# A change to a kernel

A Trainium2 kernel in raw Bass. Each change is traced through the code before it is run; then its result is given, and at the end why.

## The inputs

From the reference program:

~~~python
D_MODEL = 1024
BATCH = 1
SEQ = 512
DEPTH = 1
D_CONV = D_MODEL
CONV_A_WIDTH = 31
D_RNN = 1536
N_RNN_HEADS = 16
RNN_HEAD_DIM = D_RNN // N_RNN_HEADS
CONV_B_WIDTH = 4
LRU_C = 8.0
D_FF = 4 * D_MODEL
EPS = 1e-6
SPLITS = (D_CONV, D_CONV, D_RNN, D_RNN, D_MODEL, D_MODEL)
D_IN = sum(SPLITS)
DEPTH_2 = 2
N_A_LAYERS = DEPTH_2 // 2
N_B_LAYERS = DEPTH_2 - N_A_LAYERS
HGRN_EXPAND = 128
HGRN_HEADS = D_MODEL // HGRN_EXPAND
HGRN_DK = HGRN_EXPAND
HGRN_DV = D_MODEL // HGRN_HEADS
HGRN_CHUNK = 64
MLA_HEADS = 16
MLA_NOPE = 128
MLA_ROPE = 64
MLA_V = 128
MLA_Q_LORA = 256
MLA_KV_LORA = 256
ROPE_THETA = 10000.0
QBLOCK = 128
D_FF_2 = 4 * D_MODEL
_drawn_inputs = setup_inputs
def setup_inputs(seed=0):
    out = dict(first_inputs(seed))
    for name, value in second_inputs(seed + 1).items():
        if name != "x":
            out[name + "_2"] = value
    return out
def setup_inputs(seed=0):
    import zlib
    import numpy as np
    out = dict(_drawn_inputs(seed))
    spreads = {}
    factors = {'g_mix': 4.281,
     'conv_a_b': 2.858,
     'ln_g': 5.279,
     'ln_b': 6.024,
     'b_rg_a': 8.0,
     'b_rg_x': 8.0,
     'g_mlp': 2.754,
     'hgrn_norm_2': 3.411,
     'hgrn_g_norm_2': 4.615,
     'mla_norm_2': 8.0,
     'mla_q_norm_2': 8.0,
     'kv_in_norm_2': 8.0,
     'kv_norm_2': 8.0,
     'final_norm_2': 8.806,
     'mlp_norm_2': 3.877}
    for name, (base, spread) in spreads.items():
        noise = np.random.default_rng([zlib.crc32(name.encode()), seed]).standard_normal(out[name].shape)
        drawn = base * np.exp(spread * noise) if base else spread * noise
        out[name] = __import__('jax').numpy.asarray(drawn.astype(out[name].dtype))
    for name, factor in factors.items():
        out[name] = (out[name] * factor).astype(out[name].dtype)
    return out
~~~

## The kernel

This version passes the check below. Parts that the changes do not touch are left out, as marked.

~~~python
from contextlib import ExitStack
import numpy as np
import concourse.bass as bass
from concourse import mybir
P = 128
T = 512
TB = T // P
D = 1024
KD = D // P
D_RNN = 1536
RT = D_RNN // P
TAPS_A = 31
# ... lines 13 to 19 left out
SCALE = float(NOPE + ROPE) ** -0.5
# ... lines 21 to 53 left out
def build_program(nc, a, out):
    ctx = ExitStack()
    with ctx:
        top = [nc.sbuf_base + (-nc.sbuf_base) % 32]
        def place(name, shape, dt, at=None):
# ... lines 59 to 63 left out
        def sem(name):
            return ctx.enter_context(nc.semaphore(name))
        raw, _ = place("raw", [P, 2, 2048], F32)
        w_hi, _ = place("w_hi", [P, 2, 2048], F32R)
        w_lo, _ = place("w_lo", [P, 2, 2048], F32R)
        vec, _ = place("vec", [P, N_COLUMNS], F32)
        ident, _ = place("ident", [P, P], F32)
        ones, _ = place("ones", [P, P], F32)
        small, _ = place("small", [P, 128], F32)
        tmp, a_tmp = place("tmp", [P, 4, T], F32)
        rst, a_rst = place("rst", [P, 2, T], F32)
        X, _ = place("X", [P, KD, T], F32)
        XH, a_xh = place("XH", [P, KD, T], F32R)
        XL, _ = place("XL", [P, KD, T], F32R)
        S = top[0]
        TILE = T * 4
        x_tm, _ = place("x_tm", [P, TB, D], F32, S)
        CO, _ = place("CO", [P, KD, T], F32, S)
        LR, _ = place("LR", [P, 6, T], F32, S)
        MH, _ = place("MH", [P, KD, T], F32R, S)
        V, _ = place("V", [P, RT, T], F32, S + 8 * TILE)
        VGH, _ = place("VGH", [P, RT, T], F32R, S + 8 * TILE)
        G, _ = place("G", [P, RT, T], F32, S + 20 * TILE)
        VGL, _ = place("VGL", [P, RT, T], F32R, S + 20 * TILE)
        XBR, _ = place("XBR", [P, RT, 4 + T], F32, S + 20 * TILE)
        SBG, _ = place("SBG", [P, KD, T], F32, S + 32 * TILE)
        ML, _ = place("ML", [P, KD, T], F32R, S + 32 * TILE)
        GA, _ = place("GA", [P, KD, T], F32, S + 40 * TILE)
        M, _ = place("M", [P, KD, T], F32, S + 40 * TILE)
        PAD = TAPS_A - 1
        UP, _ = place("UP", [P, 2, PAD + T], F32, a_tmp + 2 * TILE)
        VH, _ = place("VH", [P, 3, T], F32R, a_tmp)
        VL, _ = place("VL", [P, 3, T], F32R, a_tmp + 3 * TILE)
        assert a_rst == a_tmp + 4 * TILE
        at_end = S + 48 * TILE
        FH, _ = place("FH", [P, KD, T], F32R, S)
        FL, _ = place("FL", [P, KD, T], F32R, S + KD * TILE)
        base = S
        OH, _ = place("OH", [P, KD, T], F32R, base)
        OL, _ = place("OL", [P, KD, T], F32R, base + 8 * TILE)
# ... lines 104 to 118 left out
        AH, _ = place("AH", [P, HEADS_M, T], F32R, a_xh)
        AL, _ = place("AL", [P, HEADS_M, T], F32R, S)
        base = S + 16 * TILE
        KN, _ = place("KN", [P, 4, T], F32, base)
        QN, _ = place("QN", [P, 4, T], F32, base + 4 * TILE)
        VT, _ = place("VT", [P, TB, 512], F32, base + 8 * TILE)
        TRIANGLE = TB * (TB + 1) // 2 * P
        PM, _ = place("PM", [P, 2, TRIANGLE], F32, base + 12 * TILE)
        PT, _ = place("PT", [P, TRIANGLE], F32, base + 17 * TILE)
        QR, _ = place("QR", [P, 4, T], F32, base + 20 * TILE)
        KR, _ = place("KR", [P, T], F32, base + 24 * TILE)
# ... lines 130 to 133 left out
        CKH, _ = place("CKH", [P, 2, T], F32R, base + 28 * TILE)
        CKL, _ = place("CKL", [P, 2, T], F32R, base + 30 * TILE)
        CQH, _ = place("CQH", [P, 2, T], F32R, a_tmp)
        CQL, _ = place("CQL", [P, 2, T], F32R, a_tmp + 2 * TILE)
        CK, _ = place("CK", [P, 4, T], F32, S + 8 * TILE)
        XH2, _ = place("XH2", [P, KD, T], F32R, base)
        XL2, _ = place("XL2", [P, KD, T], F32R, base + 8 * TILE)
# ... lines 141 to 143 left out
        ps = ctx.enter_context(nc.psum_tensor("ps", [P, 8, T], F32))
        raw_in = [sem("raw_in_0"), sem("raw_in_1")]
        hi_done = sem("hi_done")
        lo_done = sem("lo_done")
        halves = sem("halves")
        band_in = sem("band_in")
# ... lines 150 to 156 stand in the diff
            if name not in S_:
                S_[name] = sem(name)
            return S_[name]
        taken_over = {
            "a_exp": ("lru_b", RT), "a_mask": ("lru_e", RT), "a_max": ("lru_iv", RT), "a_nmax": ("lru_m", RT),
            "a_pm": ("lru_m1", RT), "a_pt": ("lru_r", RT), "a_ptc": ("lru_s", RT), "a_pv": ("lru_t", RT),
            "a_qk": ("lru_x", RT), "a_rs": ("vg_hi", RT), "ah_done": ("vg_t", RT), "al_done": ("vh_done", RT),
            "kn_done": ("vl_done", RT), "qn_done": ("gb_zz", RT), "qr_a": ("gb_p", RT),
# ... lines 165 to 189 left out
        def sig(n, what):
            return s_(kind_of[n] + "_" + what)
        def at(n, what, value):
            stages = kinds[kind_of[n]]
            return sig(n, what), value + sum(signals(m, what) for m in stages[:stages.index(n)])
        def half_at(c, j=1):
            return 2 * c + (5 + j)
        def col(name, k=0, n=1):
            return vec[:, COLUMN[name] + k:COLUMN[name] + k + n]
        def dcol(name, k):
            return vec[:, bass.ds(k + COLUMN[name], 1)]
# ... lines 201 to 203 left out
        def w1(t, s, kt):
            v = t[:, s, 0:kt * P].rearrange("p (k n) -> p k n", k=kt)
            return [v[:, k] for k in range(kt)]
        def rows(b):
            return slice(b * (b + 1) // 2 * P, (b + 1) * (b + 2) // 2 * P)
        class Count:
            def __init__(self, eng, name):
                self.eng, self.sem, self.at = eng, s_(name), 0
            def put(self, instruction):
                instruction.then_inc(self.sem, 1)
                self.at = self.at + 1
                return self.at
            def wait(self, value=None):
                self.eng.wait_ge(self.sem, self.at if value is None else value)
        def inverse_act(act, n, width, dst=None):
            act.activation(rst[:, 0], ps[:, 7], ACT.Ln, bias=col("eps"), scale=1.0 / width).then_inc(sig(n, "ln"), 1)
# ... lines 220 to 234 stand in the diff
                    act.activation(XH[:, k], tmp[:, 2 + k % 2], ACT.Copy).then_inc(sig(n, "hi"), 1)
# ... lines 236 to 242 stand in the diff
                dve.wait_ge(*at(n, "inv", 1))
            for k in range(KD + 1):
                if k < KD:
                    if split and k >= 2:
                        dve.wait_ge(*at(n, "lo", k - 1))
                    dve.scalar_tensor_tensor(tmp[:, 2 + k % 2] if split else X[:, k], X[:, k],
                                             col(gain, off + k), rst[:, 1], ALU.mult, ALU.mult)\
                        .then_inc(sig(n, "t"), 1)
                if split and k >= 1:
                    dve.wait_ge(*at(n, "hi", k))
                    dve.tensor_tensor(XL[:, k - 1], tmp[:, 2 + (k - 1) % 2], XH[:, k - 1].bitcast(F32),
                                      ALU.subtract).then_inc(sig(n, "lo"), 1)
        def scaled_act(act, n, ready, gain, off=0, xh=XH):
            for k in range(KD):
                act.wait_ge(*ready(k))
                act.activation(xh[:, k], X[:, k], ACT.Copy, scale=col(gain, off + k)).then_inc(sig(n, "hi"), 1)
# ... lines 259 to 265 left out
        def scaled_dve(dve, n, gain, off=0, xh=XH, xl=XL):
            for k in range(KD):
                dve.wait_ge(*at(n, "hi", k + 1))
                dve.scalar_tensor_tensor(xl[:, k], X[:, k], col(gain, off + k), xh[:, k].bitcast(F32), ALU.mult,
                                         ALU.subtract).then_inc(sig(n, "lo"), 1)
        def squares_dve(dve, n):
            for k in range(1, KD):
                dve.wait_ge(*at(n, "sq", k + 1))
                if k >= 2:
                    dve.wait_ge(*at(n, "add", k - 1))
                dve.tensor_tensor(rst[:, 0], rst[:, 0] if k >= 2 else tmp[:, 0], tmp[:, k % 4], ALU.add)\
                    .then_inc(sig(n, "add"), 1)
            dve.wait_ge(*at(n, "inv", 1))
        def squares_pe(pe, n):
            pe.wait_ge(*at(n, "add", KD - 1))
            pe.matmul(ps[:, 7], ones[:], rst[:, 0], start=True, stop=True).then_inc(sig(n, "mean"), 1)
# ... lines 282 to 290 stand in the diff
            def load8(c, s, w, col0, row0=0, waited=False):
                if not waited:
                    slot_free(c)
                v = raw[:, s].rearrange("p (k n) -> p k n", k=8)
                for h in range(2):
                    sp.dma_start(v[:, 4 * h:4 * h + 4],
                                 w[bass.ds(row0 + 512 * h, 512), bass.ds(col0, 256)]
# ... lines 298 to 415 left out
        def _(pool):
            pool.sem_inc(lo_done, 2)
# ... lines 418 to 428 left out
                    split_lo(2 * i + s, s)
        @block.scalar
        def _(act):
            def split_hi(c, s):
# ... lines 433 to 449 stand in the diff
                    for j in range(4):
                        act.wait_ge(halves, half_at(2 * i + c + j // 2, j % 2))
                        act.activation(dst[:, bass.ds(4 * i + j, 1), off:off + T], ps[:, j:j + 1], func,
                                       bias=dcol("b_in", 4 * i + bias + j)).then_inc(ev, 1)
                        if j % 2:
                            split_hi(2 * i + c + j // 2 + 2, j // 2)
            columns("xb", 3, XBR, ACT.Identity, 2 * KD, 4)
            c = FIRST["ug"]
            with act.Fori(0, 4) as i:
                for j in range(4):
                    act.wait_ge(halves, half_at(2 * i + c + j // 2, j % 2))
                    act.activation((CO, GA)[j // 2][:, bass.ds(2 * i + j % 2, 1)], ps[:, j:j + 1],
                                   (ACT.Identity, ACT.Sigmoid)[j // 2],
                                   bias=dcol("b_in", 2 * i + KD * (j // 2) + j % 2)).then_inc(ev, 1)
# ... lines 464 to 470 left out
            for k in range(KD):
# ... lines 472 to 474 left out
                act.activation(tmp[:, k % 4], CO[:, k], ACT.Square).then_inc(s_("xc_sq"), 1)
            def gelu_act(g):
                for j in range(3):
                    if g:
                        act.wait_ge(s_("gb_g"), 3 * g - 2 + j)
                    act.wait_ge(ev, 4 + 28 + 3 * g + j + 1)
                    act.activation(ps[:, 4 + j], G[:, 3 * g + j], ACT.Square).then_inc(s_("gb_zz"), 1)
                for j in range(3):
                    act.wait_ge(s_("gb_p"), 3 * g + j + 1)
                    act.activation(ps[:, 4 + j], ps[:, 4 + j], ACT.Tanh, scale=0.7978845608028654)\
                        .then_inc(s_("gb_th"), 1)
            c = FIRST["sa"]
            act.wait_ge(s_("u_done"), KD)
            for i in range(2):
                for j in range(4):
                    act.wait_ge(halves, half_at(2 * i + c + j // 2, j % 2))
                    act.activation(M[:, 4 * i + j], ps[:, j], ACT.Sigmoid, bias=col("b_in", 40 + 4 * i + j))\
# ... lines 492 to 541 stand in the diff
                    act.wait_ge(s_("m_done"), 4 * i + j + 5)
                    act.activation(MH[:, bass.ds(4 * i + j, 1)], M[:, bass.ds(4 * i + j, 1)], ACT.Copy)\
                        .then_inc(s_("mh_done"), 1)
                    split_hi(4 * i + c + j + 2, j % 2)
# ... lines 546 to 670 left out
            with act.Fori(0, 4) as i:
# ... lines 672 to 685 left out
                def exps(h):
                    for b in range(TB):
                        act.wait_ge(*att("a_nmax", 16 * i + 4 * h + b + 1))
                        act.wait_ge(*att("a_pt", 16 * i + 4 * h + b + 1))
                        act.activation(PM[:, h % 2, rows(b)], ps[:, b, 0:(b + 1) * P], ACT.Exp,
                                       bias=small[:, 100 + b:101 + b], scale=SCALE,
# ... lines 692 to 697 left out
                def out_hi(h):
                    act.wait_ge(*att("a_pv", 4 * i + h + 2))
                    act.activation(AH[:, bass.ds(4 * i + h, 1)], ps[:, 6:7], ACT.Copy).then_inc(att("ah_done", 0)[0], 1)
# ... lines 701 to 710 left out
            norm_act(act, "n_fin1", lambda k: at("mlp2", "dn", 28 + k + 1), split=False)
            for g in range(TB * 2):
                act.wait_ge(s_("y_turned"), g + 1)
                act.activation(y_tm[:, g // 2, (g % 2) * 512:(g % 2) * 512 + 512], ps[:, g % 4], ACT.Copy)\
                    .then_inc(s_("y_out"), 1)
# ... lines 716 to 722 stand in the diff
            zz, rr, ch = small[:, 48:60], small[:, 72:84], small[:, 60:72]
            lam.put(dve.tensor_scalar(nl, col("lam", 0, 12), -1.0, None, ALU.mult))
            lam.wait()
            lam.put(dve.tensor_tensor(ab, nl, col("lam", 0, 12), ALU.max))
            norm_dve(dve, "n_mix", "g_mix")
# ... lines 728 to 749 left out
            ev = s_("z_evac")
# ... lines 751 to 769 left out
            with dve.Fori(0, 4) as i:
# ... lines 771 to 775 left out
                for tap in range(TAPS_A):
                    for n in range(2):
# ... lines 778 to 785 left out
                        else:
                            dve.wait_ge(cs, base + 2 * (tap - 2) + n + 1)
                            dve.scalar_tensor_tensor(acc, src, w, acc, ALU.mult, ALU.add).then_inc(cs, 1)
                for n in range(2):
                    t = bass.ds(2 * i + n, 1)
                    dve.wait_ge(cs, base + 2 * (TAPS_A - 1) + n + 1)
                    dve.tensor_tensor(CO[:, t], CO[:, t], tmp[:, n:n + 1], ALU.add).then_inc(cs, 1)
                dve.wait_ge(cs, base + 2 * TAPS_A + 2)
            dve.wait_ge(s_("mu_done"), 1)
            for k in range(KD):
                dve.tensor_tensor(CO[:, k], CO[:, k], rst[:, 1], ALU.subtract).then_inc(s_("xc_done"), 1)
            for k in range(1, KD):
                dve.wait_ge(s_("xc_sq"), k + 1)
                if k >= 2:
                    dve.wait_ge(s_("xc_add"), k - 1)
# ... lines 801 to 806 stand in the diff
                    dve.tensor_scalar(w, w, 0.044715, 1.0, ALU.mult, ALU.add).then_inc(s_("gb_q"), 1)
                for j in range(3):
                    w = ps[:, 4 + j]
                    dve.wait_ge(s_("gb_q"), 3 * g + j + 1)
                    dve.tensor_tensor(w, w, G[:, 3 * g + j], ALU.mult).then_inc(s_("gb_p"), 1)
                for j in range(3):
# ... lines 813 to 874 stand in the diff
            c = FIRST["bo"]
            with dve.Fori(0, 2) as i:
                for j in range(4):
                    t = bass.ds(4 * i + j, 1)
                    dve.wait_ge(halves, half_at(4 * i + c + j))
# ... lines 880 to 882 left out
                    dve.tensor_tensor(M[:, t], M[:, t], SBG[:, t], ALU.add).then_inc(s_("m_done"), 1)
                    dve.wait_ge(s_("mh_done"), 4 * i + j + 1)
                    dve.tensor_tensor(ML[:, t], M[:, t], MH[:, t].bitcast(F32), ALU.subtract).then_inc(s_("ml_done"), 1)
            def residual(n, c, per, banks_free):
                xs = sig(n, "x")
                dve.wait_ge(*banks_free)
                dve.sem_inc(xs, 4)
# ... lines 890 to 906 left out
                            dve.tensor_tensor(t2, t, t, ALU.mult).then_inc(sig(n, "sq"), 1)
# ... lines 908 to 932 left out
            for k in range(KD):
                dve.wait_ge(*at("n_hg", "hi", k + 1))
                dve.scalar_tensor_tensor(XL[:, k], X[:, k], small[:, 48 + k:49 + k], XH[:, k].bitcast(F32), ALU.mult,
                                         ALU.subtract).then_inc(sig("n_hg", "lo"), 1)
            for k in range(1, KD):
                for n, acc in enumerate((HZ, HF)):
                    dve.wait_ge(s_("f_sq"), 2 * k + n + 1)
                    if k >= 2:
# ... lines 941 to 947 stand in the diff
                .then_inc(s_("h_ready"), 1)
            dve.tensor_copy(masks[:, 7 * 256:9 * 256].rearrange("p (c t) -> p c t", c=TB),
                            mk[:, 7 * 64:MASK_COLUMNS].rearrange("p (c t) -> p c t", c=1).to_broadcast([P, TB, P]))\
                .then_inc(s_("h_ready"), 1)
            dve.wait_ge(s_("lb_done"), 1)
            dve.tensor_scalar(small[:, 112:120], small[:, 88:96], -1.0, 1.0, ALU.mult, ALU.add).then_inc(s_("h_ready"), 1)
# ... lines 954 to 958 left out
            dve.tensor_tensor(rst[:, 1], rst[:, 1], rst[:, 0], ALU.mult).then_inc(s_("f_sums"), 1)
# ... lines 960 to 982 left out
            def decays_dve(h, n):
# ... lines 984 to 998 left out
                last = b4[:, :, P - 1:P].to_broadcast([P, TB, P])
                dve.tensor_tensor(HKD[:, n].rearrange("p (c t) -> p c t", t=P), last, b4, ALU.subtract)\
                    .then_inc(s_("h_kd_arg"), 1)
                for l, m in enumerate(LEVELS):
                    bv = b.rearrange("p (g u t) -> p g u t", u=2, t=m)
                    ev = HE[:, l].rearrange("p (g u t) -> p g u t", u=2, t=m)
# ... lines 1005 to 1011 left out
            def decayed_dve(h, n):
# ... lines 1013 to 1017 left out
                for l, m in enumerate(LEVELS):
                    ev = HE[:, l].rearrange("p (g u t) -> p g u t", u=2, t=m)
# ... lines 1020 to 1058 left out
            for k in range(KD):
                dve.scalar_tensor_tensor(X[:, k], X[:, k], col("g_final", k), rst[:, 0], ALU.mult, ALU.mult)\
                    .then_inc(chain.sem, 1)
# ... lines 1062 to 1064 left out
            head_dve(6, 0)
            head_dve(7, 1, more=False)
            residual("hwo", FIRST["hwo"], 2, (s_("ho_done"), HEADS_H))
            scaled("n_mlp1", "mlp_norm_2")
            mlp_dve("mlp1")
# ... lines 1070 to 1079 stand in the diff
                    dve.scalar_tensor_tensor(CK[:, 2 + k], CK[:, k], col(gain, k), inv, ALU.mult, ALU.mult)\
                        .then_inc(sig(n, "t"), 1)
                for k in range(2):
# ... lines 1083 to 1093 stand in the diff
            dve.wait_ge(s_("kr_swap"), 1)
            kc.put(dve.tensor_tensor(tmp[:, 2], ps[:, 3], sin_t[:], ALU.mult))
            kc.put(dve.tensor_tensor(KR[:], QR[:, 2], cos_t[:], ALU.mult))
# ... lines 1097 to 1103 stand in the diff
            dve.sem_inc(att("al_done", 0)[0], 1)
            with dve.Fori(0, 4) as i:
                for h in range(2):
                    dve.wait_ge(*att("qr_raw", 2 * i + h + 1))
                    dve.wait_ge(*att("qr_swap", 2 * i + h + 1))
                    dve.tensor_tensor(rst[:, 0], ps[:, 6 + h], sin_t[:], ALU.mult).then_inc(att("qr_a", 0)[0], 1)
                    dve.tensor_tensor(QR[:, h], QR[:, 2 + h], cos_t[:], ALU.mult).then_inc(att("qr_a", 0)[0], 1)
                    dve.wait_ge(*att("qr_a", 4 * i + 2 * h + 2))
                    dve.tensor_tensor(QR[:, h], QR[:, h], rst[:, 0], ALU.add).then_inc(att("qr_done", 0)[0], 1)
                    dve.wait_ge(*att("qr_done", 2 * i + h + 1))
                def row_max(h):
                    for b in range(TB):
# ... lines 1116 to 1118 left out
                        dve.tensor_tensor(dg, dg, neg_t[:], ALU.add).then_inc(att("a_mask", 0)[0], 1)
# ... lines 1120 to 1135 left out
                for h in range(4):
# ... lines 1137 to 1140 left out
                    dve.tensor_tensor(AL[:, bass.ds(4 * i + h, 1)], ps[:, 6:7], AH[:, bass.ds(4 * i + h, 1)].bitcast(F32),
                                      ALU.subtract).then_inc(att("al_done", 0)[0], 1)
            residual("mwo", FIRST["mwo"], 1, att("al_done", 1 + HEADS_M))
            scaled("n_mlp2", "mlp_norm_2", 8, XH2, XL2)
            mlp_dve("mlp2")
            norm_dve(dve, "n_fin1", "final_norm_2", split=False)
# ... lines 1147 to 1155 stand in the diff
                    mm = pe.transpose(ps[:, k % 4, b * P:(b + 1) * P], x_tm[:, b, k * P:(k + 1) * P], ident[:])
                mm.then_inc(s_("x_turned"), 1)
            def product(dst, his, los, xh, xl, start=True, stop=True):
                n = len(his)
                for k in range(n):
                    pe.matmul(dst, his[k], xh[k], start=start and k == 0, stop=False)
                    pe.matmul(dst, his[k], xl[k], start=False, stop=False)
                    mm = pe.matmul(dst, los[k], xh[k], start=False, stop=stop and k == n - 1)
                return mm
# ... lines 1165 to 1171 left out
            def tiles(t, n=KD, first=0):
                return [t[:, first + k] for k in range(n)]
            def chunk_in(c):
                pe.wait_ge(lo_done, c + 3)
            def half8(s, n, bank, xh, xl):
                product(ps[:, bank], w8(w_hi, s, n), w8(w_lo, s, n), tiles(xh), tiles(xl)).then_inc(halves, 1)
            def pair(s, bank, xh, xl, ready=None):
                h = [w8(w_hi, s, n) for n in range(2)]
                l = [w8(w_lo, s, n) for n in range(2)]
                for k in range(KD):
                    if ready is not None:
                        pe.wait_ge(*ready(k))
                    for n in range(2):
                        dst = ps[:, bank + n]
                        pe.matmul(dst, h[n][k], xh[:, k], start=k == 0, stop=False)
                        pe.matmul(dst, h[n][k], xl[:, k], start=False, stop=False)
# ... lines 1188 to 1193 stand in the diff
                    for j in range(2):
                        chunk_in(2 * i + c + j)
                        pe.wait_ge(*ev(4 * i + 2 * j + 2))
                        if j == 0 and ready is not None:
                            pair(0, 0, xh, xl, ready)
                        else:
                            half8(j, 0, 2 * j, xh, xl)
# ... lines 1201 to 1212 left out
            for i in range(2):
                for j in range(2):
                    chunk_in(2 * i + c + j)
                    pe.wait_ge(s_("z_evac"), 48 + 4 * i + 2 * j + 2)
                    half8(j, 0, 2 * j, XH, XL)
                    half8(j, 1, 2 * j + 1, XH, XL)
                if i == 0:
                    pe.wait_ge(s_("xc_add"), KD - 1)
                    pe.matmul(ps[:, 7], ones[:], rst[:, 0], start=True, stop=True).then_inc(s_("var_mm"), 1)
            c = FIRST["yaband"]
# ... lines 1223 to 1235 stand in the diff
                        wt = [[t[:, 1, (7 * gate + n) * P:(7 * gate + n + 1) * P] for n in ks] for t in (w_hi, w_lo)]
# ... lines 1237 to 1255 stand in the diff
            def mlp_pe(n, xh, xl):
                c = FIRST[n]
                def up(q, i, first=False):
                    for j in range(2):
                        chunk_in(8 * q + 2 * i + c + j)
# ... lines 1261 to 1366 left out
            def one_tile(c, s, bank, XH=XH, XL=XL):
                chunk_in(c)
                h, l = w1(w_hi, s, 8), w1(w_lo, s, 8)
                product(ps[:, bank], h[:4], l[:4], tiles(XH, 4), tiles(XL, 4), stop=False).then_inc(halves, 1)
                product(ps[:, bank], h[4:], l[4:], tiles(XH, 4, 4), tiles(XL, 4, 4), start=False).then_inc(halves, 1)
            def small_norm_pe(n):
                for k in range(2):
                    pe.wait_ge(*at(n, "sq", k + 1))
                    mm = pe.matmul(ps[:, 7], ones[:], tmp[:, k], start=k == 0, stop=k == 1)
                mm.then_inc(sig(n, "mean"), 1)
# ... lines 1377 to 1389 stand in the diff
            pe.sem_inc(att("a_pt", 0)[0], 8)
            pe.sem_inc(att("a_pv", 0)[0], 1)
            with pe.Fori(0, 4) as i:
                def part(t, s, at, k, step, n):
                    return [t[:, s, at + q * step:at + q * step + n] for q in range(k)]
                chunk_in(2 * i + c)
# ... lines 1396 to 1399 left out
                mm.then_inc(halves, 1)
# ... lines 1401 to 1403 left out
                mm.then_inc(halves, 1)
# ... lines 1405 to 1489 left out
def pack_vectors(inputs):
    cols = []
# ... lines 1492 to 1500 left out
    return np.ascontiguousarray(np.concatenate(cols, axis=1))
# ... lines 1502 to 1520 left out
~~~

## The check

Each version is built for the chip and then run in the instruction-level simulator with its race detector on. The run must end, and the outputs must be finite and agree with the reference within bounds. A version can fail by a data race, a semaphore race, a deadlock, NaN or inf, wrong values, a read of memory that it has not written, or a refusal by the build. The simulator fills memory that was never written with NaN and refuses most reads of bytes that still belong to an earlier tile. The race detector takes semaphore waits and drains, with what follows from them, as order. Queue order serves between TensorE's matmuls and transposes, except in the row-tile case below; on another engine it does not order a compute instruction's write after an earlier compute instruction's read, whatever the distance. It also counts as data races, when nothing orders them, two engines on one PSUM bank and 32-partition quadrant, reads included; two matmuls from different row tiles of one tiling mode into one bank and quadrant; and two Pool instructions in which different Q7 cores both read or both write the same 16 partitions, the cores being counted from each operand's start partition. A wait on an engine's compute instruction covers its earlier compute instructions. Most reads of SBUF or PSUM bytes last written under another tensor's name are refused, padding included.

## Change 1, to the kernel above

~~~diff
--- before.py
+++ after.py
@@ -150,7 +150,8 @@
         band_zero = sem("band_zero")
         parts_in = sem("parts_in")
         consts_in = sem("consts_in")
-        x_in = sem("x_in")
+        x_in = [sem("x_in_0"), sem("x_in_1")]
+        ident_in = sem("ident_in")
         out_done = sem("out_done")
         S_ = {}
         def s_(name):
@@ -220,15 +221,16 @@
             act.wait_ge(*at(n, "ln", 1))
             act.activation(rst[:, 1] if dst is None else dst, rst[:, 0], ACT.Exp, scale=-0.5)\
                 .then_inc(sig(n, "inv"), 1)
-        def norm_act(act, n, ready, split=True, squares=True):
-            if squares:
-                for k in range(KD):
-                    act.wait_ge(*ready(k))
-                    if k >= 2:
-                        act.wait_ge(*at(n, "mean", k - 1))
-                    act.activation(tmp[:, k % 2], X[:, k], ACT.Square).then_inc(sig(n, "sq"), 1)
-                act.wait_ge(*at(n, "mean", KD))
-                inverse_act(act, n, D)
+        def norm_act(act, n, ready, split=True, first=None):
+            for k in range(KD):
+                act.wait_ge(*ready(k))
+                if k >= 4:
+                    act.wait_ge(*at(n, "mean", k - 3))
+                act.activation(tmp[:, k % 4], X[:, k], ACT.Square).then_inc(sig(n, "sq"), 1)
+            if first is not None:
+                first()
+            act.wait_ge(*at(n, "mean", KD))
+            inverse_act(act, n, D)
             if split:
                 for k in range(KD):
                     act.wait_ge(*at(n, "t", k + 1))
@@ -236,7 +238,7 @@
         def norm_pe(pe, n):
             for k in range(KD):
                 pe.wait_ge(*at(n, "sq", k + 1))
-                pe.matmul(ps[:, 7], ones[:], tmp[:, k % 2], start=k == 0, stop=k == KD - 1)\
+                pe.matmul(ps[:, 7], ones[:], tmp[:, k % 4], start=k == 0, stop=k == KD - 1)\
                     .then_inc(sig(n, "mean"), 1)
         def norm_dve(dve, n, gain, off=0, split=True, invert=True):
             if invert:
@@ -282,9 +284,11 @@
         block = ctx.enter_context(nc.Block())
         @block.sync
         def _(sp):
-            sp.dma_start(x_tm[:], a["x"].rearrange("b (t p) d -> p (b t) d", p=P)).then_inc(x_in, 16)
+            sp.dma_start(ident[:], a["ident"]).then_inc(ident_in, 16)
+            for h in range(2):
+                cols = slice(h * 512, h * 512 + 512)
+                sp.dma_start(x_tm[:, :, cols], a["x"][:, :, cols].rearrange("b (t p) d -> p (b t) d", p=P)).then_inc(x_in[h], 16)
             sp.dma_start(vec[:], a["vectors"]).then_inc(consts_in, 16)
-            sp.dma_start(ident[:], a["ident"]).then_inc(consts_in, 16)
             sp.dma_start(ones[:], a["ones"]).then_inc(consts_in, 16)
             def slot_free(c):
                 sp.wait_ge(lo_done, c + 1)
@@ -433,17 +437,15 @@
                 act.wait_ge(raw_in[s], 16 * (c - s) + 32)
                 act.wait_ge(halves, 2 * c + 2)
                 act.activation(w_hi[:, s], raw[:, s], ACT.Copy).then_inc(hi_done, 1)
-            split_hi(0, 0)
-            split_hi(1, 1)
-            act.wait_ge(consts_in, 48)
             for k in range(KD):
                 act.wait_ge(s_("x_turned"), k + 1)
                 act.activation(X[:, k], ps[:, k % 4], ACT.Copy).then_inc(s_("x_fm"), 1)
-            norm_act(act, "n_mix", lambda k: (s_("x_fm"), k + 1))
+            act.wait_ge(consts_in, 32)
+            act.sem_inc(s_("z_evac"), 4)
+            norm_act(act, "n_mix", lambda k: (s_("x_fm"), k + 1), first=lambda: (split_hi(0, 0), split_hi(1, 1)))
             act.wait_ge(s_("lam_abs"), 2)
             act.activation(small[:, 24:36], small[:, 12:24], ACT.Exp, scale=-1.0).then_inc(s_("lam_e"), 1)
             ev = s_("z_evac")
-            act.sem_inc(ev, 4)
             def columns(stage, iters, dst, func, bias, off=0):
                 c = FIRST[stage]
                 with act.Fori(0, iters) as i:
@@ -492,50 +494,48 @@
                         .then_inc(ev, 1)
                     if j % 2:
                         split_hi(2 * i + c + j // 2 + 2, j // 2)
-                        gelu_act(2 * i + j // 2)
+                        for g in {(0, 0): (0,), (0, 1): (1, 2), (1, 0): (3,), (1, 1): ()}[i, j // 2]:
+                            gelu_act(g)
                 if i == 0:
                     act.wait_ge(s_("var_mm"), 1)
                     act.activation(rst[:, 0], ps[:, 7], ACT.Ln, bias=col("eps"), scale=1.0 / D)\
                         .then_inc(s_("ln_inv"), 1)
                     act.wait_ge(s_("ln_inv"), 1)
                     act.activation(rst[:, 1], rst[:, 0], ACT.Exp, scale=-0.5).then_inc(s_("ln_inv"), 1)
+                    for k in range(KD):
+                        act.wait_ge(s_("ln_y"), k + 1)
+                        if k >= 4:
+                            act.wait_ge(s_("ln_u"), k - 3)
+                        act.activation(tmp[:, k % 4], CO[:, k], ACT.Sigmoid, bias=col("ln_b", k)).then_inc(s_("ln_sg"), 1)
             act.wait_ge(halves, half_at(c + 3))
             for k in range(KD):
-                act.wait_ge(s_("ln_y"), k + 1)
-                act.activation(tmp[:, 2 + k % 2], tmp[:, k % 2], ACT.Sigmoid, bias=col("ln_b", k))\
-                    .then_inc(s_("ln_sg"), 1)
                 act.wait_ge(s_("ln_u"), k + 1)
-                act.activation(XH[:, k], tmp[:, 2 + k % 2], ACT.Copy).then_inc(s_("uh_done"), 1)
+                act.activation(XH[:, k], CO[:, k], ACT.Copy).then_inc(s_("uh_done"), 1)
             c = FIRST["yaband"]
             act.wait_ge(s_("ch_done"), 2)
             act.wait_ge(s_("ul_done"), KD)
             with act.Fori(0, 4) as i:
-                for j in range(3):
-                    act.wait_ge(halves, half_at(2 * i + c - 1))
-                    act.activation(VH[:, j], V[:, bass.ds(3 * i + j, 1)], ACT.Copy).then_inc(s_("vh_done"), 1)
                 split_hi(2 * i + c + 2, 0)
-                for j in range(3):
-                    act.wait_ge(halves, half_at(2 * i + c + 1))
-                    act.wait_ge(s_("lru_done"), 3 * i + 3)
-                    act.activation(LR[:, j], ps[:, j], ACT.Sigmoid, bias=dcol("b_rg_a", 3 * i + j))\
-                        .then_inc(s_("lru_r"), 1)
+                act.wait_ge(halves, half_at(2 * i + c + 1))
+                act.wait_ge(s_("lru_done"), 3 * i + 3)
                 for j in range(3):
                     act.activation(LR[:, 3 + j], ps[:, 3 + j], ACT.Sigmoid, bias=dcol("b_rg_x", 3 * i + j))\
                         .then_inc(s_("lru_x"), 1)
                 for j in range(3):
+                    act.activation(LR[:, j], ps[:, j], ACT.Sigmoid, bias=dcol("b_rg_a", 3 * i + j))\
+                        .then_inc(s_("lru_r"), 1)
+                for j in range(3):
                     act.wait_ge(s_("lru_r"), 3 * i + j + 1)
-                    act.activation(ps[:, j], LR[:, j], ACT.Tanh, scale=small[:, bass.ds(3 * i + 60 + j, 1)])\
+                    act.wait_ge(s_("lru_iv"), 3 * i + j + 1)
+                    act.activation(LR[:, 3 + j], LR[:, j], ACT.Tanh, scale=small[:, bass.ds(3 * i + 60 + j, 1)])\
                         .then_inc(s_("lru_t"), 1)
+                for j in range(3):
                     act.wait_ge(s_("lru_t"), 3 * i + j + 1)
                     act.activation(LR[:, j], LR[:, j], ACT.Exp, scale=small[:, bass.ds(3 * i + 24 + j, 1)])\
                         .then_inc(s_("lru_e"), 1)
                 for j in range(3):
-                    act.activation(ps[:, j], ps[:, j], ACT.Sqrt, scale=-1.0).then_inc(s_("lru_s"), 1)
+                    act.activation(LR[:, 3 + j], LR[:, 3 + j], ACT.Sqrt, scale=-1.0).then_inc(s_("lru_s"), 1)
                 split_hi(2 * i + c + 3, 1)
-                for j in range(3):
-                    act.wait_ge(s_("vg_t"), 3 * i + j + 1)
-                    act.activation(VGH[:, bass.ds(3 * i + j, 1)], G[:, bass.ds(3 * i + j, 1)], ACT.Copy)\
-                        .then_inc(s_("vg_hi"), 1)
             c = FIRST["bo"]
             with act.Fori(0, 2) as i:
                 for j in range(4):
@@ -716,7 +716,7 @@
         @block.vector
         def _(dve):
             dve.memset(XBR[:, :, 0:4], 0.0).then_inc(s_("pads"), 1)
-            dve.wait_ge(consts_in, 48)
+            dve.wait_ge(consts_in, 32)
             lam = Count(dve, "lam_abs")
             chain = Count(dve, "chain")
             nl, ab, e, sm = small[:, 0:12], small[:, 12:24], small[:, 24:36], small[:, 36:48]
@@ -801,6 +801,15 @@
                 dve.tensor_tensor(rst[:, 0], rst[:, 0] if k >= 2 else tmp[:, 0], tmp[:, k % 4], ALU.add)\
                     .then_inc(s_("xc_add"), 1)
             for g in range(RT // 3):
+                if g == 3:
+                    dve.wait_ge(s_("ln_inv"), 2)
+                    for k in range(KD):
+                        dve.scalar_tensor_tensor(CO[:, k], CO[:, k], col("ln_g", k), rst[:, 1], ALU.mult, ALU.mult)\
+                            .then_inc(s_("ln_y"), 1)
+                    for k in range(KD):
+                        dve.wait_ge(s_("ln_sg"), k + 1)
+                        dve.scalar_tensor_tensor(CO[:, k], CO[:, k], col("ln_b", k), tmp[:, k % 4], ALU.add, ALU.mult)\
+                            .then_inc(s_("ln_u"), 1)
                 for j in range(3):
                     w = ps[:, 4 + j]
                     dve.wait_ge(s_("gb_zz"), 3 * g + j + 1)
@@ -813,62 +822,62 @@
                     dve.wait_ge(s_("gb_th"), 3 * g + j + 1)
                     dve.scalar_tensor_tensor(G[:, 3 * g + j], ps[:, 4 + j], 1.0, G[:, 3 * g + j], ALU.add, ALU.mult)\
                         .then_inc(s_("gb_g"), 1)
-            dve.wait_ge(s_("ln_inv"), 2)
-            for k in range(KD + 1):
-                if k < KD:
-                    if k >= 2:
-                        dve.wait_ge(s_("ln_u"), k - 1)
-                    dve.scalar_tensor_tensor(tmp[:, k % 2], CO[:, k], col("ln_g", k), rst[:, 1], ALU.mult, ALU.mult)\
-                        .then_inc(s_("ln_y"), 1)
-                if k >= 1:
-                    dve.wait_ge(s_("uh_done"), k)
-                    dve.tensor_tensor(XL[:, k - 1], tmp[:, 2 + (k - 1) % 2], XH[:, k - 1].bitcast(F32), ALU.subtract)\
-                        .then_inc(s_("ul_done"), 1)
-                if k < KD:
-                    dve.wait_ge(s_("ln_sg"), k + 1)
-                    if k >= 2:
-                        dve.wait_ge(s_("ul_done"), k - 1)
-                    dve.scalar_tensor_tensor(tmp[:, 2 + k % 2], tmp[:, k % 2], col("ln_b", k), tmp[:, 2 + k % 2],
-                                             ALU.add, ALU.mult).then_inc(s_("ln_u"), 1)
             c = FIRST["yaband"]
-            dve.wait_ge(s_("ul_done"), KD)
             dve.sem_inc(s_("lru_done"), 3)
             dve.sem_inc(s_("ma_done"), 2)
-            with dve.Fori(0, 4) as i:
+            for k in range(KD):
+                dve.wait_ge(s_("uh_done"), k + 1)
+                dve.tensor_tensor(XL[:, k], CO[:, k], XH[:, k].bitcast(F32), ALU.subtract).then_inc(s_("ul_done"), 1)
+            def gate_input(i):
+                for j in range(3):
+                    dve.tensor_scalar(VH[:, j:j + 1], V[:, bass.ds(3 * i + j, 1)], 1.0, None, ALU.mult).then_inc(s_("vh_done"), 1)
+                for j in range(3):
+                    dve.wait_ge(s_("vh_done"), 3 * i + j + 1)
+                    dve.tensor_tensor(VL[:, j:j + 1], V[:, bass.ds(3 * i + j, 1)], VH[:, j:j + 1].bitcast(F32),
+                                      ALU.subtract).then_inc(s_("vl_done"), 1)
+            def group(i, last=False):
                 tiles = [(j, bass.ds(3 * i + j, 1), 3 * i + j + 1) for j in range(3)]
-                for j, t, n in tiles:
-                    dve.wait_ge(s_("vh_done"), n)
-                    dve.tensor_tensor(VL[:, j:j + 1], V[:, t], VH[:, j:j + 1].bitcast(F32), ALU.subtract)\
-                        .then_inc(s_("vl_done"), 1)
                 for j in range(2):
                     dve.wait_ge(halves, half_at(2 * i + c, j))
                     m = M[:, bass.ds(2 * i + j, 1)]
                     dve.tensor_tensor(m, m, ps[:, 6 + j:7 + j], ALU.mult).then_inc(s_("ma_done"), 1)
+                dve.wait_ge(halves, half_at(2 * i + c + 1))
+                if not last:
+                    gate_input(i + 1)
                 for j, t, n in tiles:
                     dve.wait_ge(s_("lru_x"), n)
-                    dve.tensor_tensor(LR[:, 3 + j:4 + j], LR[:, 3 + j:4 + j], V[:, t], ALU.mult).then_inc(s_("lru_iv"), 1)
+                    dve.wait_ge(s_("vl_done"), n)
+                    dve.tensor_tensor(V[:, t], LR[:, 3 + j:4 + j], V[:, t], ALU.mult).then_inc(s_("lru_iv"), 1)
                 for j, t, n in tiles:
                     dve.wait_ge(s_("lru_e"), n)
                     dve.wait_ge(s_("lru_s"), n)
-                    dve.scalar_tensor_tensor(ps[:, j], LR[:, j], 1.0, ps[:, j], ALU.add, ALU.mult).then_inc(s_("lru_m"), 1)
+                    dve.scalar_tensor_tensor(LR[:, 3 + j], LR[:, j], 1.0, LR[:, 3 + j], ALU.add, ALU.mult)\
+                        .then_inc(s_("lru_m"), 1)
                 for j, t, n in tiles:
                     dve.wait_ge(s_("lru_m"), n)
-                    dve.memset(ps[:, j, 0:1], 1.0).then_inc(s_("lru_m1"), 1)
+                    dve.memset(LR[:, 3 + j, 0:1], 1.0).then_inc(s_("lru_m1"), 1)
                 for j, t, n in tiles:
                     dve.wait_ge(s_("lru_m1"), n)
                     dve.wait_ge(s_("lru_iv"), n)
-                    dve.tensor_tensor(LR[:, 3 + j], LR[:, 3 + j], ps[:, j], ALU.mult).then_inc(s_("lru_b"), 1)
+                    dve.tensor_tensor(V[:, t], V[:, t], LR[:, 3 + j:4 + j], ALU.mult).then_inc(s_("lru_b"), 1)
                 for j, t, n in tiles:
                     dve.wait_ge(s_("lru_b"), n)
-                    dve.wait_ge(s_("vl_done"), n)
-                    dve.tensor_tensor_scan(V[:, t].rearrange("p a t -> p (a t)"), LR[:, j], LR[:, 3 + j], 0.0,
-                                           ALU.mult, ALU.add).then_inc(s_("lru_done"), 1)
+                    v = V[:, t].rearrange("p a t -> p (a t)")
+                    dve.tensor_tensor_scan(v, LR[:, j], v, 0.0, ALU.mult, ALU.add).then_inc(s_("lru_done"), 1)
                 for j, t, n in tiles:
                     dve.wait_ge(s_("lru_done"), 3 * i + j + 4)
                     dve.scalar_tensor_tensor(G[:, t], G[:, t], 0.5, V[:, t], ALU.mult, ALU.mult).then_inc(s_("vg_t"), 1)
                 for j, t, n in tiles:
+                    dve.wait_ge(s_("vg_t"), n)
+                    dve.tensor_scalar(VGH[:, t], G[:, t], 1.0, None, ALU.mult).then_inc(s_("vg_hi"), 1)
+                for j, t, n in tiles:
                     dve.wait_ge(s_("vg_hi"), n)
                     dve.tensor_tensor(VGL[:, t], G[:, t], VGH[:, t].bitcast(F32), ALU.subtract).then_inc(s_("vg_lo"), 1)
+            dve.wait_ge(s_("ln_u"), KD)
+            gate_input(0)
+            with dve.Fori(0, 3) as i:
+                group(i)
+            group(3, last=True)
             dve.wait_ge(s_("vg_lo"), RT)
             dve.sem_inc(s_("m_done"), 4)
             dve.sem_inc(s_("yb_evac"), 4)
@@ -941,7 +950,7 @@
                         dve.wait_ge(s_("f_add"), 2 * (k - 2) + n + 1)
                     dve.tensor_tensor(acc[:], acc[:] if k >= 2 else tmp[:, 2 * n], tmp[:, 2 * n + k % 2], ALU.add)\
                         .then_inc(s_("f_add"), 1)
-            dve.wait_ge(consts_in, 48 + 32)
+            dve.wait_ge(consts_in, 32 + 32)
             mk = HE[:, 0:2].rearrange("p l t -> p (l t)")
             dve.tensor_copy(masks[:, 0:7 * 256].rearrange("p (l c t) -> p l c t", l=7, c=TB),
                             mk[:, 0:7 * 64].rearrange("p (l c t) -> p l c t", l=7, c=1).to_broadcast([P, 7, TB, 64]))\
@@ -1070,10 +1079,10 @@
             scaled_dve(dve, "n_kv", "kv_in_norm_2")
             squares_dve(dve, "n_kv")
             scaled_dve(dve, "n_mla", "mla_norm_2", 0, XH2, XL2)
-            def small_copy(n, ready):
+            def small_copy(n, ready, bank):
                 for k in range(2):
                     dve.wait_ge(halves, ready[k])
-                    dve.tensor_tensor(CK[:, k], ps[:, k], rst[:, 1], ALU.mult).then_inc(sig(n, "c"), 1)
+                    dve.tensor_tensor(CK[:, k], ps[:, bank + k], rst[:, 1], ALU.mult).then_inc(sig(n, "c"), 1)
             def small_norm_dve(n, gain, hi, lo, inv):
                 dve.wait_ge(*at(n, "inv", 1))
                 for k in range(2):
@@ -1083,11 +1092,11 @@
                     dve.wait_ge(*at(n, "hi", k + 1))
                     dve.tensor_tensor(lo[:, k], CK[:, 2 + k], hi[:, k].bitcast(F32), ALU.subtract).then_inc(sig(n, "lo"), 1)
             c = FIRST["kvq"]
-            small_copy("ckv", [half_at(c, 0), half_at(c, 1)])
+            small_copy("ckv", [half_at(c, 0), half_at(c, 1)], 0)
             dve.wait_ge(halves, half_at(c + 1))
             dve.tensor_tensor(QR[:, 2], ps[:, 2], rst[:, 1], ALU.mult).then_inc(s_("kr_raw"), 1)
             small_norm_dve("ckv", "kv_norm_2", CKH, CKL, tmp[:, 3])
-            dve.wait_ge(consts_in, 48 + 32 + 64)
+            dve.wait_ge(consts_in, 32 + 32 + 64)
             dve.wait_ge(s_("kr_raw"), 1)
             dve.wait_ge(*at("ckv", "lo", 2))
             kc = chain
@@ -1097,7 +1106,7 @@
             kc.wait()
             kc.put(dve.tensor_tensor(KR[:], KR[:], tmp[:, 2], ALU.add))
             kc.wait()
-            small_copy("cq", [half_at(c + 2), half_at(c + 3)])
+            small_copy("cq", [half_at(c + 2), half_at(c + 3)], 4)
             dve.wait_ge(*at("cq", "c", 2))
             small_norm_dve("cq", "mla_q_norm_2", CQH, CQL, rst[:, 1])
             dve.wait_ge(*at("cq", "lo", 2))
@@ -1147,9 +1156,9 @@
         @block.tensor
         def _(pe):
             pe.sem_inc(halves, 4)
-            pe.wait_ge(consts_in, 48)
-            pe.wait_ge(x_in, 16)
+            pe.wait_ge(ident_in, 16)
             for k in range(KD):
+                pe.wait_ge(x_in[k // 4], 16)
                 if k >= 4:
                     pe.wait_ge(s_("x_fm"), k - 3)
                 for b in range(TB):
@@ -1188,6 +1197,7 @@
                         mm = pe.matmul(dst, l[n][k], xh[:, k], start=False, stop=k == KD - 1)
                         if k == KD - 1:
                             mm.then_inc(halves, 1)
+            pe.wait_ge(consts_in, 32)
             norm_pe(pe, "n_mix")
             def plain(c, iters, ev, xh, xl, ready=None):
                 with pe.Fori(0, iters) as i:
@@ -1223,13 +1233,14 @@
             pe.wait_ge(s_("ln_inv"), 1)
             pe.wait_ge(s_("z_evac"), 4 + 56)
             pe.wait_ge(s_("gb_g"), RT)
-            with pe.Fori(0, 4) as i:
+            def ya_band(i, i_after=None):
                 chunk_in(2 * i + c)
                 pe.wait_ge(s_("ma_done"), 2 * i + 2)
                 pair(0, 6, XH, XL, lambda k: (s_("ul_done"), k + 1))
                 chunk_in(2 * i + c + 1)
                 pe.wait_ge(s_("vl_done"), 3 * i + 3)
-                pe.wait_ge(s_("lru_done"), 3 * i + 3)
+                if i_after is not None:
+                    pe.wait_ge(*i_after(i))
                 for gate in range(2):
                     for o in range(3):
                         ks = [n for n, (r, q) in enumerate(BAND) if q == o]
@@ -1237,19 +1248,32 @@
                         mm = product(ps[:, 3 * gate + o], wt[0], wt[1],
                                      [VH[:, BAND[n][0]] for n in ks], [VL[:, BAND[n][0]] for n in ks])
                     mm.then_inc(halves, 1)
+            ya_band(0)
+            with pe.Fori(1, 4) as i:
+                ya_band(i, lambda i: (s_("lru_r"), 3 * i))
             def single(c, kt, ev, xh, xl, banks=(0, 1, 2, 3), ready=None):
                 with pe.Fori(0, 2) as i:
-                    for j in range(4):
-                        chunk_in(4 * i + c + j)
-                        pe.wait_ge(*ev(4 * i + j + 1))
-                        h, l = w1(w_hi, j % 2, kt), w1(w_lo, j % 2, kt)
-                        for k in range(kt):
-                            if ready is not None and j == 0:
+                    for pair_ in range(2):
+                        if pair_ == 0 and ready is not None:
+                            for j in range(2):
+                                chunk_in(4 * i + c + j)
+                                pe.wait_ge(*ev(4 * i + j + 1))
+                            for k in range(kt):
                                 pe.wait_ge(*ready(k))
-                            mm = product(ps[:, banks[j]], h[k:k + 1], l[k:k + 1], [xh[:, k]], [xl[:, k]],
-                                         start=k == 0, stop=k == kt - 1)
-                            if k in (kt // 2 - 1, kt - 1):
-                                mm.then_inc(halves, 1)
+                                for j in range(2):
+                                    mm = product(ps[:, banks[j]], [w1(w_hi, j, kt)[k]], [w1(w_lo, j, kt)[k]], [xh[:, k]],
+                                                 [xl[:, k]], start=k == 0, stop=k == kt - 1)
+                                    if k == kt - 1:
+                                        mm.then_inc(halves, 2)
+                            continue
+                        for j in (2 * pair_, 2 * pair_ + 1):
+                            chunk_in(4 * i + c + j)
+                            pe.wait_ge(*ev(4 * i + j + 1))
+                            h, l = w1(w_hi, j % 2, kt), w1(w_lo, j % 2, kt)
+                            n = kt // 2
+                            product(ps[:, banks[j]], h[:n], l[:n], tiles(xh, n), tiles(xl, n), stop=False).then_inc(halves, 1)
+                            product(ps[:, banks[j]], h[n:], l[n:], tiles(xh, n, n), tiles(xl, n, n), start=False)\
+                                .then_inc(halves, 1)
             pe.wait_ge(s_("ma_done"), 2 + KD)
             single(FIRST["bo"], RT, lambda v: (s_("yb_evac"), v), VGH, VGL, BO_BANKS, lambda k: (s_("vg_lo"), k + 1))
             plain(FIRST["wo"], 2, lambda v: at("wo", "x", v), MH, ML, lambda k: (s_("ml_done"), k + 1))
@@ -1377,13 +1401,13 @@
             pe.wait_ge(*at("mlp1", "dn", 36))
             one_tile(c + 1, 1, 2)
             squares_pe(pe, "n_kv")
+            pe.wait_ge(*at("n_mla", "lo", KD))
+            one_tile(c + 2, 0, 4, XH2, XL2)
             small_norm_pe("ckv")
-            pe.wait_ge(consts_in, 48 + 32 + 64)
+            pe.wait_ge(consts_in, 32 + 32 + 64)
             pe.wait_ge(s_("kr_raw"), 1)
             pe.matmul(ps[:, 3], swap_t[:], QR[:, 2], start=True, stop=True).then_inc(s_("kr_swap"), 1)
-            pe.wait_ge(*at("n_mla", "lo", KD))
-            one_tile(c + 2, 0, 0, XH2, XL2)
-            one_tile(c + 3, 1, 1, XH2, XL2)
+            one_tile(c + 3, 1, 5, XH2, XL2)
             small_norm_pe("cq")
             c = FIRST["att"]
             pe.wait_ge(*at("cq", "lo", 2))
~~~

### Trace

1. Hunks in order.
- Semaphores: `x_in` becomes two, and `ident_in` is new.
- `norm_act`/`norm_pe`: squares rotate over `tmp[:, k % 4]`, and a `first` callback is added.
- SP: `ident` goes first, x comes in two column halves, and `consts_in` now carries `vec` and `ones` (32).
- ACT start: chunks 0 and 1 are split after the squares, and `sem_inc(z_evac, 4)` comes earlier.
- ACT `sa`: gelu groups are spread 0 / 1,2 / 3 / none. The layer-norm sigmoid runs after `i == 0`, on `CO` and `tmp`.
- ACT `yaband`: `VH`, `VGH` move to DVE, and tanh and sqrt now sit in `LR[:, 3+j]`.
- DVE: layer norm in place in `CO`, `gate_input`, `group`, in-place scan on `V`.
- PE: split x waits, `ya_band` peeled, `single` interleaves two banks with `then_inc(halves, 2)`. In `kvq`, tile c+2 moves up to bank 4 and tile c+3 goes to bank 5.

2. Start. PE transposes k=0..3 after `ident_in` 16 and `x_in[0]` 16, and k=4..7 after `x_in[1]`. The source is columns k*128, so 0..511 belong to half 0. Bank k%4 is reused after `x_fm` k-3. Every `ones` or `vec` reader printed waits `consts_in` 32, and the later thresholds are 64 and 128, each 16 lower as required.

3. Could the early `sem_inc(z_evac, 4)` free banks that ACT still reads? An increment by the sequencer does not mean earlier ACT work has completed. The first PE write to bank 0 is in the pair gated by `n_mix` readiness, and "lo" follows "hi", "t", "inv" and all `x_fm`. Banks 2 and 3 come later on PE, so the data chain carries the order.

4. Squares. ACT k=4 writes `tmp[:, 0]` after mean 1, and k=7 writes slot 3 after mean 4. DVE "t" writes to `tmp[:, 2]` wait for "inv", hence for mean 8. `split_hi(0,0)` needs halves 2 and `split_hi(1,1)` needs halves 4, and `pe.sem_inc(halves, 4)` gives both. PE's mean matmuls need no chunk, so there is no cycle. For `n_fin1`, slots 2 and 3 are newly written after `dn` 31 and 32. The mlp lines that might use them are left out.

5. Gelu and layer norm order. ACT runs g0, g1, g2, Ln, Exp, eight sigmoids, then i=1 with g3. DVE runs g0..g2, then at `g == 3` waits `ln_inv` 2, does ln_y x8, ln_u x8, then g3. ACT g2 waits `gb_g` 4+j, produced by DVE g1. Sigmoid k=4 waits `ln_u` 1, which needs only `ln_sg` 1. `var_mm` needs `xc_add` 7, which DVE gives before gelu. No cycle appears.

6. Hazards there. Sigmoid overwrites `tmp[:, 0]`, whose earlier readers were the `xc_add` steps; `var_mm` follows `xc_add` 7. DVE ln_u k reads `CO[:, k]` written by DVE ln_y, and overwrites what ACT read; `ln_sg` k+1 orders both. The value remains (y + b) * sigmoid(y + b).

7. `LR` lies on `CO` tiles 0..5, and `CO` now feeds `XH` and `XL`. Does ACT write `LR` too early? `act.wait_ge(s_("ul_done"), KD)` stands before the loop, and each ul waits on uh, so both readers are finished. `XH` is overwritten only after `half_at(c + 3)` of `sa`.

8. `gate_input(0)` writes `VH` on `tmp` 0..2 and `VL` on `tmp` 3 and `rst` 0..1. The wait `ln_u` KD covers the DVE reads of `tmp` and `rst[:, 1]`, and `ln_inv` 2 covers ACT's and PE's reads of `rst[:, 0]`. `gate_input(i + 1)` follows `half_at(2 * i + c + 1)`, where both gate increments have arrived, so PE has finished with `VH` and `VL`. It reads V tiles 3i+3..3i+5; for i=2 these are 9..11, in bounds and not yet altered. The multiply by 1.0 takes F32 SBUF to F32R SBUF, as other DVE outputs do.

9. Group 0 by hand. ACT writes `LR[3..5]` (x), then `LR[0..2]` (r). DVE iv waits `lru_x` n and `vl_done` n, then writes V. Tanh overwrites `LR[3+j]` only after `lru_iv` n. Exp overwrites `LR[j]` after `lru_t`. Sqrt reads tanh outputs whose `lru_t` waits have passed. DVE m waits e and s, m1 waits m, b waits m1, the scan waits b. The scan reads and writes V at identical addresses, each element read before its own write. ACT i=1 rewrites `LR` after `lru_done` 6 = 3 + 3. The last group gives `lru_done` 15, matching 3*3+3+3.

10. `VGH` sits on V and `VGL` on G. Write of `VGH[t]` follows `vg_t` n, the last reader of `V[t]`. `VGL[t]` follows `vg_hi` n. Names match at each read, since G is read before `VGL[t]` replaces it.

11. PSUM banks. PE gates for i≥1 wait `lru_r` 3i; the x activations precede the r ones on ACT and are covered, so banks 0..5 are clear and DVE no longer uses them. Gate 0 is behind `gb_g` 12 and `z_evac` 60. Banks 6 and 7 follow `ma_done` 2i+2. ACT's second split per trip awaits DVE's m inputs only, and DVE's `gate_input` needs nothing from ACT, so PE i+1 can proceed.

12. `single`, bo. At i=0 PE waits chunks c and c+1; ACT's last yaband trip split both. At i=1 it waits c+4 and c+5, split in ACT i=0 trips j=2 and 3, after `m_done` from PE's finished tiles. `yb_evac` 5 and 6 come from DVE i=0. The open groups are in different banks. Halves rise 2 per tile, and printed bo waits use only full values. The Trainium skill gives compute semaphores as increments of 1; is an increment of 2 on a matmul refused? No printed tool message shows a refusal, so this remains a small risk.

13. `kvq`. Tile c+2 goes to bank 4 after `dn` 36, when mlp1 is evacuated. DVE reads 4 and 5 after halves of c+2 and c+3; `cq` lo precedes attention. PE now needs chunk c+2 before the ckv mean. `n_mla` lo precedes `small_copy("ckv")` on DVE, so that wait closes. Whether ACT's split of c+2 precedes its ckv inverse is in left-out lines; the opposite order would deadlock.

14. Weighing. No printed line gives a fault. The riskiest new access is `LR` written over `CO`, closed by `act.wait_ge(s_("ul_done"), KD)`. Residual doubts are the unseen ACT order in `kvq` and the increment of 2. The forecast is that the version passes.

Verdict before the run: it passes the check (chance of passing: 75 in 100).

### Result

The version passed the check.

## Why change 1 passed

A near version failed with a semaphore race:

~~~text
SemaphoreRace: PE (I-6763) waits for semaphore $108 consts_in >= 16, which can be met by SP (I-123) (incremented it to 16) and also by SP (I-127) (incremented it to 48): on hardware the wait may pass after either.
~~~

From that version to this one (the hunks that bear on the fault; 2 others are left out):

~~~diff
--- before.py
+++ after.py
@@ -151,5 +151,6 @@
         parts_in = sem("parts_in")
         consts_in = sem("consts_in")
-        x_in = sem("x_in")
+        x_in = [sem("x_in_0"), sem("x_in_1")]
+        ident_in = sem("ident_in")
         out_done = sem("out_done")
         S_ = {}
@@ -284,8 +285,8 @@
         @block.sync
         def _(sp):
-            sp.dma_start(ident[:], a["ident"]).then_inc(consts_in, 16)
+            sp.dma_start(ident[:], a["ident"]).then_inc(ident_in, 16)
             for h in range(2):
                 cols = slice(h * 512, h * 512 + 512)
-                sp.dma_start(x_tm[:, :, cols], a["x"][:, :, cols].rearrange("b (t p) d -> p (b t) d", p=P)).then_inc(x_in, 16)
+                sp.dma_start(x_tm[:, :, cols], a["x"][:, :, cols].rearrange("b (t p) d -> p (b t) d", p=P)).then_inc(x_in[h], 16)
             sp.dma_start(vec[:], a["vectors"]).then_inc(consts_in, 16)
             sp.dma_start(ones[:], a["ones"]).then_inc(consts_in, 16)
@@ -440,5 +441,5 @@
                 act.wait_ge(s_("x_turned"), k + 1)
                 act.activation(X[:, k], ps[:, k % 4], ACT.Copy).then_inc(s_("x_fm"), 1)
-            act.wait_ge(consts_in, 48)
+            act.wait_ge(consts_in, 32)
             act.sem_inc(s_("z_evac"), 4)
             norm_act(act, "n_mix", lambda k: (s_("x_fm"), k + 1), first=lambda: (split_hi(0, 0), split_hi(1, 1)))
@@ -716,5 +717,5 @@
         def _(dve):
             dve.memset(XBR[:, :, 0:4], 0.0).then_inc(s_("pads"), 1)
-            dve.wait_ge(consts_in, 48)
+            dve.wait_ge(consts_in, 32)
             lam = Count(dve, "lam_abs")
             chain = Count(dve, "chain")
@@ -950,5 +951,5 @@
                     dve.tensor_tensor(acc[:], acc[:] if k >= 2 else tmp[:, 2 * n], tmp[:, 2 * n + k % 2], ALU.add)\
                         .then_inc(s_("f_add"), 1)
-            dve.wait_ge(consts_in, 48 + 32)
+            dve.wait_ge(consts_in, 32 + 32)
             mk = HE[:, 0:2].rearrange("p l t -> p (l t)")
             dve.tensor_copy(masks[:, 0:7 * 256].rearrange("p (l c t) -> p l c t", l=7, c=TB),
@@ -1096,5 +1097,5 @@
             dve.tensor_tensor(QR[:, 2], ps[:, 2], rst[:, 1], ALU.mult).then_inc(s_("kr_raw"), 1)
             small_norm_dve("ckv", "kv_norm_2", CKH, CKL, tmp[:, 3])
-            dve.wait_ge(consts_in, 48 + 32 + 64)
+            dve.wait_ge(consts_in, 32 + 32 + 64)
             dve.wait_ge(s_("kr_raw"), 1)
             dve.wait_ge(*at("ckv", "lo", 2))
@@ -1156,7 +1157,7 @@
         def _(pe):
             pe.sem_inc(halves, 4)
-            pe.wait_ge(consts_in, 16)
+            pe.wait_ge(ident_in, 16)
             for k in range(KD):
-                pe.wait_ge(x_in, 16 + 16 * (k // 4))
+                pe.wait_ge(x_in[k // 4], 16)
                 if k >= 4:
                     pe.wait_ge(s_("x_fm"), k - 3)
@@ -1197,5 +1198,5 @@
                         if k == KD - 1:
                             mm.then_inc(halves, 1)
-            pe.wait_ge(consts_in, 48)
+            pe.wait_ge(consts_in, 32)
             norm_pe(pe, "n_mix")
             def plain(c, iters, ev, xh, xl, ready=None):
@@ -1404,5 +1405,5 @@
             one_tile(c + 2, 0, 4, XH2, XL2)
             small_norm_pe("ckv")
-            pe.wait_ge(consts_in, 48 + 32 + 64)
+            pe.wait_ge(consts_in, 32 + 32 + 64)
             pe.wait_ge(s_("kr_raw"), 1)
             pe.matmul(ps[:, 3], swap_t[:], QR[:, 2], start=True, stop=True).then_inc(s_("kr_swap"), 1)
~~~

The place most easily broken is the start. PE now begins its transposes once `ident` and half of x have landed, instead of waiting for every constant. The near version did this with `pe.wait_ge(consts_in, 16)`, while `ident`, `vec` and `ones` all incremented `consts_in` to 16, 32 and 48. The message names that wait and says it can be met by SP I-123 or by I-127. These are likely the `ident` and `ones` copies.

The skill's DMA page gives the hazard: DMAs in flight finish independently, so early engine completions of one can fill another's count. It advises one semaphore per in-flight slot. PE could then have read `ident` before it had all landed.

Here `pe.wait_ge(ident_in, 16)` has one DMA behind it, and `pe.wait_ge(x_in[k // 4], 16)` has one DMA per half. `consts_in` carries only `vec` and `ones` at the start. ACT, DVE and PE wait for their total, 32, so no initial wait asks for a partial count. The later thresholds fall by the same 16, to 64 and 128.

The deciding rule, for DMAs that increment one semaphore: an increment that a wait does not count must be ordered after that wait or after the increments that it counts. The near version's effect on a chip is not run.

The trace in hindsight. The forecast was right. Step 2 decided the start: it recounted 32, 64 and 128 and paired each x half with its wait. It did not ask whether one `consts_in` wait could be met by different DMAs, which is the fault the split semaphores prevent.

Step 11 is false in "awaits DVE's m inputs only": before the second split ACT waits for `lru_done` 3i+3 and for `lru_iv` 3i+j+1, and no wait there concerns the m step.

The pass settles, for this checker, the two open doubts: `then_inc(halves, 2)` on a matmul is accepted, and the ACT order in `kvq` does not deadlock. Step 13, and the `yb_evac` count in step 12, rested on left-out lines.

To carry over. When a change lets an engine start after only some of several DMAs, check that each early wait has a semaphore of its own, or waits for the full total of all DMAs then in flight on it, or that each increment it does not count is ordered after it or after those it counts, and that every later threshold moves by the same amount.
